# A change to a kernel

A Trainium2 kernel in Tile for eight cores. Each change is traced through the code before it is run; then its result is given, and at the end why.

## The inputs

From the reference program:

~~~python
D_MODEL = 1024
BATCH = 1
SEQ = 2048
DEPTH = 1
D_MIX = D_MODEL
D_LRU = D_MIX // 2
LRU_HEADS = 8
LRU_HEAD_DIM = D_LRU // LRU_HEADS
LRU_CONV = 4
LRU_C = 8.0
D_POOL = D_MIX - D_LRU
POOL_WINDOWS = (2, 4, 8, 16)
POOL_GROUPS = len(POOL_WINDOWS)
POOL_GROUP_DIM = D_POOL // POOL_GROUPS
D_IN = 2 * D_LRU + D_POOL
D_FF = 3 * D_MODEL
FFN_CONV = 3
D_PLE = 256
EPS = 1e-6
kernel_name = 'hybrid_rglru_pool_block'
_drawn_inputs = setup_float32
def setup_float32(seed: int = 0) -> dict:
    key = jax.random.key(0)
    ks = jax.random.split(key, 26)
    f32 = jnp.float32
    def nrm(k, shape, fan_in):
        return jax.random.normal(k, shape, f32) * (fan_in ** -0.5)
    def gain(k, shape):
        return 1.0 + 0.05 * jax.random.normal(k, shape, f32)
    def small(k, shape):
        return 0.02 * jax.random.normal(k, shape, f32)
    a_target = jax.random.uniform(ks[9], (DEPTH, D_LRU), f32, 0.9, 0.999)
    base = a_target ** (1.0 / LRU_C)
    lam = jnp.log(base) - jnp.log1p(-base)
    return {
        'x': jax.random.normal(ks[0], (BATCH, SEQ, D_MODEL), f32),
        'p': jax.random.normal(ks[1], (DEPTH, BATCH, SEQ, D_PLE), f32),
        'g_mix': gain(ks[2], (DEPTH, D_MODEL)),
        'w_in': nrm(ks[3], (DEPTH, D_MODEL, D_IN), D_MODEL),
        'w_conv_lru': nrm(ks[4], (DEPTH, LRU_CONV, D_LRU), LRU_CONV),
        'b_conv_lru': small(ks[5], (DEPTH, D_LRU)),
        'w_a': nrm(ks[6], (DEPTH, LRU_HEADS, LRU_HEAD_DIM, LRU_HEAD_DIM), LRU_HEAD_DIM),
        'b_a': small(ks[7], (DEPTH, D_LRU)),
        'w_x': nrm(ks[8], (DEPTH, LRU_HEADS, LRU_HEAD_DIM, LRU_HEAD_DIM), LRU_HEAD_DIM),
        'b_x': small(ks[10], (DEPTH, D_LRU)),
        'lam': lam,
        'w_pool': nrm(ks[11], (DEPTH, POOL_GROUPS, POOL_GROUP_DIM, POOL_GROUP_DIM), POOL_GROUP_DIM),
        'b_pool': small(ks[12], (DEPTH, D_POOL)),
        'pool_scale': gain(ks[13], (DEPTH, D_POOL)),
        'w_out': nrm(ks[14], (DEPTH, D_MIX, D_MODEL), D_MIX),
        'g_ffn': gain(ks[15], (DEPTH, D_MODEL)),
        'w_up': nrm(ks[16], (DEPTH, D_MODEL, 2 * D_FF), D_MODEL),
        'w_conv_ffn': nrm(ks[17], (DEPTH, FFN_CONV, 2 * D_FF), FFN_CONV),
        'b_conv_ffn': small(ks[18], (DEPTH, 2 * D_FF)),
        'w_down': nrm(ks[19], (DEPTH, D_FF, D_MODEL), D_FF),
        'g_ple': gain(ks[20], (DEPTH, D_MODEL)),
        'w_ple_gate': nrm(ks[21], (DEPTH, D_MODEL, D_MODEL), D_MODEL),
        'b_ple_gate': small(ks[22], (DEPTH, D_MODEL)),
        'w_ple_proj': nrm(ks[23], (DEPTH, D_PLE, D_MODEL), D_PLE),
        'g_final': gain(ks[24], (D_MODEL,)),
    }
def setup_float32(seed=0):
    import zlib
    import numpy as np
    out = dict(_drawn_inputs(seed))
    spreads = {}
    factors = {'b_a': 36.713,
     'b_x': 28.019,
     'b_pool': 4.837,
     'b_conv_ffn': 4.577,
     'g_ple': 8.0,
     'b_ple_gate': 47.963}
    for name, (base, spread) in spreads.items():
        noise = np.random.default_rng([zlib.crc32(name.encode()), seed]).standard_normal(out[name].shape)
        drawn = base * np.exp(spread * noise) if base else spread * noise
        out[name] = __import__('jax').numpy.asarray(drawn.astype(out[name].dtype))
    for name, factor in factors.items():
        out[name] = (out[name] * factor).astype(out[name].dtype)
    return out
def setup_inputs():
    return {k: jnp.asarray(v).astype(jnp.bfloat16) for k, v in setup_float32(0).items()}
~~~

## The kernel

This version passes the check below. Parts that the changes do not touch are left out, as marked.

~~~python
from contextlib import ExitStack
import numpy as np
from concourse import bass, mybir
from concourse.libnrt import (PhysicalAddress, get_dma_mask_from_physical,
                              logical_to_physical_core_id)
from concourse.masks import make_identity
AF = mybir.ActivationFunctionType
ALU = mybir.AluOpType
F32 = mybir.dt.float32
BF16 = mybir.dt.bfloat16
ET = mybir.EngineType
AX = mybir.AxisListType
ALL = ("core_a", "core_b", "hbm")
P = 128
D = 1024
T = 256
HF = 2
J = T + HF
HX = 18
NX = T + HX
W = 512
KD = D // P
FF = 3072
NP = FF // P
EPS = 1e-6
GROUPS = [list(range(8))]
WINDOWS = (2, 4, 8, 16)
def input_shard_spec():
    return {"p": (None, None, ALL, None)}
def _core_tables():
    t = np.zeros((8, 64 + 64 + 80), np.float32)
    for c in range(8):
        t[c, 0] = 1.0 if c > 0 else 0.0
        m = np.array([1.0 if r < c else 0.0 for r in range(8)], np.float32)
        t[c, 8:40] = np.tile(m, 4)
        later = 1.0 - m
        later[0] = 0.0
        t[c, 40:72] = np.tile(later, 4)
        m[0] = 0.0
        t[c, 152:184] = np.tile(m, 4)
        for g, w in enumerate(WINDOWS):
            for j in range(HX):
                tok = c * T - HF + j
                t[c, 80 + g * HX + j] = w / min(max(tok, 0) + 1, w)
    return t
def kernel(tc, ins, outs):
    nc = tc.nc
# ... lines 48 to 56 left out
    NT = tab_np.shape[1]
    tab_d = nc.inline_tensor(tab_np, name="core_tab")
    with ExitStack() as es:
        cst = es.enter_context(tc.sbuf_pool(name="cst", bufs=1))
        wp = es.enter_context(tc.sbuf_pool(name="wp", bufs=7))
        wd = es.enter_context(tc.sbuf_pool(name="wd", bufs=6))
        es.enter_context(tc.manual_schedule(engines={ET.PE, ET.SP}))
        ps = es.enter_context(tc.psum_pool(name="ps", bufs=8))
        front = ExitStack()
        front.enter_context(tc.manual_schedule(engines={ET.Activation, ET.DVE, ET.Pool}))
        def bank(name, dt=F32):
            return ps.tile([P, W if dt == F32 else 2 * W], dt, name=name, tag="bk")
        def wchunk(src2d, c, name, parts=1, hold=False):
            t = wp.tile([P, KD, W], BF16, name=name, tag="w")
            if hold:
                gate_loads(t)
            n = W // parts
            for h in range(parts):
                nc.sync.dma_start(
                    out=t[:, :, h * n:(h + 1) * n],
                    in_=src2d[:, c * W + h * n:c * W + (h + 1) * n].rearrange("(k p) f -> p k f", p=P))
            return t
        xo = cst.tile([P, 2, D], BF16, name="xo")
        xh = cst.tile([P, D], BF16, name="xh")
        tab = cst.tile([P, NT], F32, name="tab")
        wab = cst.tile([P, 2, 4, P], BF16, name="wab")
        stA = cst.tile([P, P], BF16, name="stA")
        stB = cst.tile([P, P], BF16, name="stB")
        warm = cst.tile([P, W], BF16, name="warm")
        eps = cst.tile([P, 1], F32, name="eps")
        dve.memset(eps[:], EPS)
        nc.scalar.preload_act_table_set("natural_log_exp_and_others")
        dve.memset(warm[:], 0.0)
        dve.memset(stA[:], 0.0)
        dve.memset(xh[:], 0.0)
        dve.memset(wab[:], 0.0)
        ident = cst.tile([P, P], BF16, name="ident")
        make_identity(nc, ident[:])
        every = cst.tile([P, 8, 8], F32, name="every")
        exch = ExitStack()
        xcc = exch.enter_context(tc.collective(replica_groups=GROUPS, shared_outs=[every[:]], sems=1))
        for a in range(2):
            nc.sync.dma_start(out=xo[:, a, :], in_=x[0, bass.ds(pid * T + a * P, P), :])
        hoff = (pid_act + 7) % 8 * T + (T - HX)
        nc.scalar.dma_start(out=xh[:HX], in_=x[0, bass.ds(hoff, HX), :])
        w_in = ins["w_in"][0]
        nc.sync.dma_start(
            out=tab[:], in_=tab_d[bass.ds(pid, 1), :].partition_broadcast(P))
        def rows_of(names, t):
            r, at = 0, {}
            for k, eng in names:
                ap = ins[k][0]
                ap = ap.rearrange("k c -> (k c)") if len(ap.shape) == 2 else ap
                m = ap.shape[0] // P
                eng.dma_start(out=t[r:r + m, :], in_=ap.rearrange("(r c) -> r c", c=P))
                at[k] = r
                r += m
            return at, r
        stL = cst.tile([12, P], BF16, name="stL")
        nc.scalar.dma_start(out=stL[0:4], in_=ins["lam"][0].rearrange("(r c) -> r c", c=P))
        nc.scalar.dma_start(out=stL[4:12], in_=ins["g_mix"][0].rearrange("(r c) -> r c", c=P))
        atA, nA = rows_of((("w_conv_lru", nc.sync), ("b_conv_lru", pool),
                           ("b_a", pool), ("b_x", pool)), stA)
        w_lru = wchunk(w_in, 0, "w_lru", 2)
        for q, nm in enumerate(("w_a", "w_x")):
            wv = ins[nm][0].rearrange("(c two) i j -> two i c j", two=2)
            for h in range(2):
                pool.dma_start(out=wab[h * 64:(h + 1) * 64, q, :, h * 64:(h + 1) * 64], in_=wv[h])
        mhalf = cst.tile([P, 5], F32, name="mhalf")
        dve.memset(mhalf[:, :1], -0.5)
        dve.memset(mhalf[:, 1:], -1.0)
        mean1 = cst.tile([P, P], BF16, name="mean1")
        dve.memset(mean1[:], 1.0 / D)
        wps = bank("wps")
        for i in range(8):
            mm(wps[:], warm[:, :P], warm[:], start=True, stop=True)
        w_pl = wchunk(w_in, 2, "w_pl")
        atB, nB = rows_of([(k, nc.sync) for k in ("b_pool", "pool_scale", "g_ffn", "g_ple")], stB)
        wpool = cst.tile([P, 4, P], BF16, name="wpool")
        nc.sync.dma_start(out=wpool[:], in_=ins["w_pool"][0].rearrange("g c d -> c g d"))
        stf = cst.tile([96, 2, P], BF16, name="stf")
        wcf = ins["w_conv_ffn"][0].rearrange("k (r c) -> (k r) c", c=P)
        nc.sync.dma_start(out=stf[0:96, 0, :], in_=wcf[0:96])
        nc.sync.dma_start(out=stf[0:48, 1, :], in_=wcf[96:144])
        nc.sync.dma_start(out=stf[48:96, 1, :], in_=ins["b_conv_ffn"][0].rearrange("(r c) -> r c", c=P))
        w_gt = wchunk(w_in, 1, "w_gt")
        w_out = [wchunk(ins["w_out"][0], c, f"w_out{c}") for c in (0, 1)]
        ptok = cst.tile([P, 2, 256], BF16, name="ptok")
        wproj = cst.tile([P, 2, D], BF16, name="wproj")
        def transpose_cols(src, n, name):
            pst = bank("pst", BF16)
            nc.tensor.transpose(pst[:, :n], src, ident[:n, :n])
            t = cst.tile([P, n], F32, name=name)
            dve.tensor_copy(t[:], pst[:, :n])
            return t
        mxs = ExitStack()
        mx = mxs.enter_context(tc.sbuf_pool(name="mx", bufs=1))
        stat = cst.tile([P, 8], F32, name="stat")
        sm = cst.tile([P, 24, 4], F32, name="sm")
        ab, e, d2, s, s2, q, sp, s4 = (sm[:, i, :] for i in range(8))
        junk = mx.tile([P, D], BF16, name="junk", tag="j1")
        junk2 = mx.tile([P, D], BF16, name="junk2", tag="j2")
        rst = cst.tile([P, 4], F32, name="rst")
        dgr = mx.tile([P, 3, P], BF16, name="dgr")
# ... lines 161 to 163 left out
        dve.scalar_tensor_tensor(junk2[:, X1:], xo[:, 1, X1:], 1.0 / D, xo[:, 1, X1:], ALU.mult, ALU.mult,
                                 accum_out=stat[:, 3:4])
        dve.tensor_scalar(stat[:, 4:5], stat[:, 3:4], EPS, None, ALU.add)
        for i in range(4):
            mm(wps[:], warm[:, :P], warm[:], start=True, stop=True)
        lamT = transpose_cols(stL[:], 12, "lamT")
        for i in range(4):
            mm(wps[:], warm[:, :P], warm[:], start=True, stop=True)
        lam = lamT[:, 0:4]
        dve.tensor_scalar(sp, lam, -1.0, 0.0, ALU.mult, ALU.max)
        act(junk[:], xo[:, 0, :], AF.Square, scale=1.0 / 32, accum_out=stat[:, 0:1])
        act(junk[:, :X1], xo[:, 1, :X1], AF.Square, scale=1.0 / 32, accum_out=stat[:, 2:3])
        act(rst[:, 0:2], stat[:, 0:2], AF.Ln, bias=eps[:])
        act(rst[:, 2:3], stat[:, 2:3], AF.Ln, bias=stat[:, 4:5])
        act(rst[:, 0:2], rst[:, 0:2], AF.Exp, scale=-0.5)
        act(rst[:, 2:3], rst[:, 2:3], AF.Exp, scale=-0.5)
        act(ab, lam, AF.Abs)
        act(e, ab, AF.Exp, scale=-1.0)
        dve.tensor_scalar(dgr[:, 0, :], ident[:], rst[:, 0:1], None, ALU.mult)
        dve.tensor_scalar(dgr[:, 2, :HX], ident[:, :HX], rst[:, 1:2], tab[:, 0:1], ALU.mult, ALU.mult)
        dve.tensor_scalar(dgr[:, 1, :], ident[:], rst[:, 2:3], None, ALU.mult)
        colA = transpose_cols(stA[:], P, "colA")
        def ca_(nm, i=0, n=1):
            return colA[:, atA[nm] + i:atA[nm] + i + n]
        uT = mx.tile([P, KD, NX], BF16, name="uT", tag="uT")
        pts = [bank("ptr") for _ in range(KD)]
        def first_rows(k):
            mm(pts[k][:, HX:HX + P], xo[:, 0, k * P:(k + 1) * P], dgr[:, 0, :], start=True, stop=True,
               skip_group_check=True)
        for k in range(KD - 1):
            first_rows(k)
        for k in range(KD):
            pt_ = pts[k]
            if k == KD - 1:
                first_rows(k)
            sl = slice(k * P, (k + 1) * P)
            mm(pt_[:, HX + P:NX], xo[:, 1, sl], dgr[:, 1, :], start=False, stop=True, skip_group_check=True)
            mm(pt_[:, 0:HX], xh[:, sl], dgr[:, 2, :HX], start=False, stop=True, skip_group_check=True)
            if k % 2 == 0:
                dve.tensor_scalar(uT[:, k, :], pt_[:, :NX], lamT[:, 4 + k:5 + k], None, ALU.mult)
            else:
                act(uT[:, k, :], pt_[:, :NX], AF.Identity, scale=lamT[:, 4 + k:5 + k])
        nc.scalar.preload_act_table_set("exp_and_others")
        half = cst.tile([P, 28], F32, name="half")
        pool.tensor_scalar(half[:], colA[:, atA["w_conv_lru"]:atA["w_conv_lru"] + 28], 0.5, 1.0, ALU.mult, ALU.mult)
        one = 1.0
        pool.tensor_scalar(d2, e, 2.0, one, ALU.add, ALU.mult)
        pool.tensor_tensor(d2, d2, mhalf[:, 1:5], ALU.pow)
        pool.tensor_tensor(s, e, d2, ALU.mult)
        pool.tensor_tensor(s2, s, s, ALU.mult)
        pool.tensor_scalar(q, s2, 1.0 / 13, 1.0 / 11, ALU.mult, ALU.add)
        for c_ in (9, 7, 5, 3, 1):
            pool.tensor_tensor(q, q, s2, ALU.mult)
            pool.tensor_scalar(q, q, 1.0 / c_, one, ALU.add, ALU.mult)
        pool.tensor_tensor(q, q, s, ALU.mult)
        pool.tensor_scalar(q, q, 2.0, one, ALU.mult, ALU.mult)
        pool.tensor_tensor(sp, q, sp, ALU.add)
        pool.tensor_scalar(s4, sp, 4.0, one, ALU.mult, ALU.mult)
        def hc(nm, i):
            o = atA[nm] - atA["w_conv_lru"] + i
            return half[:, o:o + 1]
        def inproj(w, c, lo, name, z=None, ks=range(KD)):
            z = z or bank(name)
            for k in ks:
                mm(z[:, :NX - lo], w[:, k, c * P:(c + 1) * P], uT[:, k, lo:],
                   start=(k == 0), stop=(k == KD - 1))
            return z
        LZ = HX - HF - 3
        NL = NX - LZ
        NZ = NX - 1
        xc = mx.tile([P, 4, J], F32, name="xc")
        xcb = mx.tile([P, 4, J], BF16, name="xcb")
        tg = mx.tile([P, 4, 2, J], F32, name="tg")
        vv = mx.tile([P, 4, J], F32, name="vv")
        vs = mx.tile([P, 4], F32, name="vs")
        av = mx.tile([P, 4, J], F32, name="av")
        a2 = mx.tile([P, 4, J], F32, name="a2")
        tt = mx.tile([P, 4, J], F32, name="tt", tag="tt")
        hh = mx.tile([P, 4, J], F32, name="hh")
        pp = xc
        zp = mx.tile([P, 4, NZ], BF16, name="zp")
        yT = mx.tile([P, KD, J], BF16, name="yT")
        mine = mx.tile([P, 4, 2], F32, name="mine")
        zero = mx.tile([P, J], F32, name="zero")
        wpa = cst.tile([P, 3, 4, P], BF16, name="wpa")
        pool.memset(zero[:], 0.0)
        def conv_act(c, z):
            if c == 0:
                dve.tensor_scalar(xc[:, c, :], z[:, 3:3 + J], hc("w_conv_lru", 12 + c), hc("b_conv_lru", c),
                                  ALU.mult, ALU.add)
                return
            act(xc[:, c, :], z[:, 3:3 + J], AF.Identity, scale=hc("w_conv_lru", 12 + c),
                bias=hc("b_conv_lru", c))
        def conv(*steps):
            for c, k in steps:
                dve.scalar_tensor_tensor(xcb[:, c, :] if k == 2 else xc[:, c, :], zs[c][:, k:k + J],
                                         hc("w_conv_lru", 4 * k + c), xc[:, c, :], ALU.mult, ALU.add)
        def mask_xc(pr):
            m = pr_(xcb, pr)[:, :, 0:HF]
            dve.tensor_scalar(m, m, tab[:, 0:1], None, ALU.mult)
        def gate(c):
            for q_, nm in enumerate(("b_a", "b_x")):
                g = bank("g")
                mm(g[:, :J], wab[:, q_, c, :], xcb[:, c, :], start=True, stop=True)
                act(tg[:, c, q_, :], g[:, :J], AF.Tanh, bias=hc(nm, c))
        def vcol(c):
            dve.scalar_tensor_tensor(vv[:, c, :], tg[:, c, 0, :], 1.0, s4[:, c:c + 1].to_broadcast([P, J]),
                                     ALU.add, ALU.mult, accum_out=vs[:, c:c + 1])
        def pr_(t, pr):
            return t[:, 2 * pr:2 * pr + 2, :]
        def gx(pr):
            return tg[:, 2 * pr:2 * pr + 2, 1, :]
        def pool_in(g, z=None):
            if z is None:
                z = inproj(w_pl, g, 1, "zp")
            if g == 3:
                return z
            act(zp[:, g, :], z[:, :NZ], AF.Identity)
        l1 = mx.tile([P, 4, NZ], BF16, name="l1", tag="l1")
        l2 = mx.tile([P, 3, NZ], BF16, name="l2", tag="l2")
        def pool_sums(g):
            pool.tensor_tensor(l1[:, g, 1:], zp[:, g, 1:], zp[:, g, :NZ - 1], ALU.add)
            if g:
                pool.tensor_tensor(l2[:, g - 1, 3:], l1[:, g, 3:], l1[:, g, 1:NZ - 2], ALU.add)
        def p_scan(c):
            dve.tensor_tensor_scan(pp[:, c, :], av[:, c, :], zero[:], 1.0, ALU.mult, ALU.add)
        zs = [inproj(w_lru, c, LZ, "zl") for c in range(4)]
        for g, w in enumerate(WINDOWS):
            pool.tensor_scalar(wpa[:, 0, g, :], wpool[:, g, :], 1.0 / w, 1.0, ALU.mult, ALU.mult)
            pool.tensor_scalar(wpa[:, 1, g, :], wpool[:, g, :], -1.0, 1.0, ALU.mult, ALU.mult)
        for c in range(3):
            conv_act(c, zs[c])
        conv((0, 0), (0, 1), (1, 0), (0, 2), (1, 1))
        gate(0)
        conv((2, 0), (1, 2), (2, 1))
        conv_act(3, zs[3])
        pool_in(0)
        vcol(0)
        gate(1)
        conv((3, 0), (2, 2), (3, 1))
        vcol(1)
        conv((3, 2),)
        mask_xc(0)
        pool_in(1)
        pool_sums(0)
        pool_sums(1)
        z2 = inproj(w_pl, 2, 1, "zp", None, range(5))
        gate(2)
        inproj(w_pl, 2, 1, "zp", z2, range(5, KD))
        gate(3)
        act(pr_(tt, 0), pr_(vv, 0), AF.Tanh)
        act(pr_(a2, 0), pr_(vv, 0), AF.Exp, scale=-2.0)
        dve.scalar_tensor_tensor(gx(0), gx(0), 1.0, pr_(xcb, 0), ALU.add, ALU.mult)
        vcol(2)
        pst = bank("pst", BF16)
        nc.tensor.transpose(pst[:, 192:192 + nB], stB[:nB], ident[:nB, :nB])
        for i in range(2):
            nc.tensor.transpose(pst[:, 96 * i:96 * i + 96], stf[:, i, :], ident[:96, :96])
        cols = cst.tile([P, 192 + nB], F32, name="cols")
        dve.tensor_copy(cols[:], pst[:, :192 + nB])
        colB = cols[:, 192:192 + nB]
        def cb_(nm, i=0, n=1):
            return colB[:, atB[nm] + i:atB[nm] + i + n]
        bps = sm[:, 12, :]
        vcol(3)
        dve.tensor_copy(zp[:, 2, :], z2[:, :NZ])
        zp3 = pool_in(3)
        mask_xc(1)
        act(pr_(tt, 1), pr_(vv, 1), AF.Tanh)
        act(pr_(a2, 1), pr_(vv, 1), AF.Exp, scale=-2.0)
        dve.tensor_tensor(vs[:], vs[:], vv[:, :, T], ALU.subtract)
        dve.scalar_tensor_tensor(gx(1), gx(1), 1.0, pr_(xcb, 1), ALU.add, ALU.mult)
        dve.tensor_tensor(vs[:], vs[:], vv[:, :, T + 1], ALU.subtract)
        dve.scalar_tensor_tensor(pr_(tt, 0), pr_(a2, 0), 1.0, pr_(tt, 0), ALU.add, ALU.mult)
        dve.tensor_copy(zp[:, 3, :], zp3[:, :NZ])
        dve.scalar_tensor_tensor(pr_(tt, 1), pr_(a2, 1), 1.0, pr_(tt, 1), ALU.add, ALU.mult)
        act(pr_(av, 0), pr_(vv, 0), AF.Exp, scale=-1.0)
        NS = NZ - J + HX
        o = NZ - J
        l3 = mx.tile([P, NS], F32, name="l3", tag="j2")
        lw = mx.tile([P, 2, NZ], BF16, name="lw", tag="j1")
        sbc = mx.tile([P, 4, HX], BF16, name="sbc")
        def small(g, src):
            pool.tensor_tensor(sbc[:, g, :], src[:, o:NS], tab[:, 80 + g * HX:80 + (g + 1) * HX], ALU.mult)
        def third(g, dst):
            pool.tensor_tensor(dst[:, 7:], l2[:, g - 1, 7:], l2[:, g - 1, 3:NZ - 4], ALU.add)
        small(0, l1[:, 0])
        small(1, l2[:, 0])
        pool.tensor_tensor(bps, cb_("b_pool", 0, 4), cb_("pool_scale", 0, 4), ALU.mult)
        pool_sums(2)
        third(2, lw[:, 0])
        small(2, lw[:, 0])
        pool_sums(3)
        third(3, lw[:, 1])
        pool.tensor_tensor(l3[:, 15:NS], lw[:, 1, 15:NS], lw[:, 1, 7:NS - 8], ALU.add)
        small(3, l3)
        yps = [bank("yp") for _ in range(2)]
        hps = {}
        def wo(d, k):
            return w_out[d // 4][:, k, (d % 4) * P:(d % 4 + 1) * P]
        def residual(*ds_):
            for d in ds_:
                hp = hps[d]
                sl = slice(d * P, (d + 1) * P)
                mm(hp[:, 0:HF], xh[:, sl], ident[:, HX - HF:HX], start=True, stop=False,
                   skip_group_check=True)
                for a in range(2):
                    mm(hp[:, HF + a * P:HF + (a + 1) * P], xo[:, a, sl], ident[:], start=False, stop=False,
                       skip_group_check=True)
        def pool_half(ds_, ks):
            for k in ks:
                for d in ds_:
                    mm(hps[d][:, :J], wo(d, 4 + k), yT[:, 4 + k, :], start=False, stop=False,
                       skip_group_check=True)
        def pool_out(g):
            yp = yps[g % 2]
            src = (l1[:, 0], l2[:, 0], lw[:, 0], lw[:, 1])[g]
            mm(yp[:, :J], wpa[:, 1, g, :], zp[:, g, o:], start=True, stop=False, skip_group_check=True)
            for sft in range(0, WINDOWS[g], 8):
                mm(yp[:, HX:J], wpa[:, 0, g, :], src[:, o + HX - sft:NZ - sft], start=False,
                   stop=False, skip_group_check=True)
            mm(yp[:, 0:HX], wpa[:, 0, g, :], sbc[:, g, :], start=False, stop=True, skip_group_check=True)
        def pool_act(g):
            if g == 1:
                dve.tensor_scalar(yT[:, 5, :], yps[1][:, :J], cb_("pool_scale", 1), bps[:, 1:2], ALU.mult, ALU.add)
                return
            act(yT[:, 4 + g, :], yps[g % 2][:, :J], AF.Identity, scale=cb_("pool_scale", g), bias=bps[:, g:g + 1])
        gg = vv
        zg = [inproj(w_gt, c, HX - HF, "zg") for c in (0, 1)]
        pool_out(0)
        pool_out(1)
        zg += [inproj(w_gt, c, HX - HF, "zg") for c in (2, 3)]
        p_scan(0)
        p_scan(1)
        act(mine[:, :, 0], vs[:], AF.Exp, scale=-1.0)
        pool_act(0)
        act(pr_(tt, 0), pr_(tt, 0), AF.Sqrt)
        act(pr_(tt, 1), pr_(tt, 1), AF.Sqrt)
        act(pr_(av, 1), pr_(a2, 1), AF.Sqrt)
        pool_act(1)
        for pr in range(2):
            if pr == 0:
                dve.tensor_tensor(gx(pr), pr_(tt, pr), gx(pr), ALU.mult)
            for c in (2 * pr, 2 * pr + 1):
                if pr == 1:
                    pool.tensor_tensor(tg[:, c, 1, :], tt[:, c, :], tg[:, c, 1, :], ALU.mult)
                dve.tensor_tensor_scan(hh[:, c, :], av[:, c, :], tg[:, c, 1, :], 0.0, ALU.mult, ALU.add)
        dve.tensor_copy(mine[:, :, 1], hh[:, :, T - 1])
        (recv,) = xcc.sems
        xcc.remote_dma_broadcast_einops(
            every[:], mine[:].rearrange("p a b -> p (a b)"), remote_sem=recv,
            repeat="R p f -> S p R f")
        xcc.wait_inc(recv, 16, acquire=[every[:]])
        exch.close()
        for d in (0, 1):
            hps[d] = bank("hp")
        residual(0, 1)
        pool_half((0, 1), (0, 1))
        for c in range(4):
            act(gg[:, c, :], zg[c][:, :J], AF.Gelu_apprx_tanh)
        for g in (2, 3):
            pool_out(g)
            pool_act(g)
        nc.scalar.preload_act_table_set("natural_log_exp_and_others")
        def gated(c):
            dve.tensor_tensor(pp[:, c, :], pp[:, c, :], gg[:, c, :], ALU.mult)
        for c in range(4):
            pool.tensor_tensor(hh[:, c, :], hh[:, c, :], gg[:, c, :], ALU.mult)
        gated(0)
        gated(1)
        p_scan(2)
        p_scan(3)
        ca = mx.tile([P, 4, 8], F32, name="ca")
        ch = mx.tile([P, 4, 8], F32, name="ch")
        co = mx.tile([P, 4, 8], F32, name="co")
# ... lines 439 to 444 left out
        gated(2)
        dve.tensor_tensor(flat(ca[:]), flat(ca[:]), tab[:, 40:72], ALU.add)
        gated(3)
        dve.tensor_tensor_scan(flat(co[:]), flat(ca[:]), flat(ch[:]), 0.0, ALU.mult, ALU.add)
        for c in range(4):
            dve.scalar_tensor_tensor(yT[:, c, :], pp[:, c, :], co[:, c, 7:8], hh[:, c, :],
                                     ALU.mult, ALU.add)
        hT = cst.tile([P, KD, J], BF16, name="hT")
        vT = cst.tile([P, KD, J], BF16, name="vT")
        hg = cst.tile([P, KD, J], BF16, name="hg")
        sq = mx.tile([P, KD, J], BF16, name="sq", tag="dgc")
        for d in (6, 7, 2, 3, 4, 5):
            hps[d] = bank("hp")
        for ds_ in ((2, 3, 4, 5), (6, 7)):
            residual(*ds_)
            pool_half(ds_, (0, 1))
        pool_half(range(KD), (2, 3))
        def sumsq(d):
            mm(ss[:, :J], mean1[:], sq[:, d, :], start=(d == 3), stop=(d == KD - 1))
        def lru_half(d, ks):
            for k in ks:
                mm(hps[d][:, :J], wo(d, k), yT[:, k, :], start=False, stop=(k == 3), skip_group_check=True)
        for d in range(4):
            lru_half(d, (0, 1))
        for d in range(KD):
            hp = hps[d]
            lru_half(d, (2, 3) if d < 4 else range(4))
            if d >= 6:
                act(hT[:, d, :], hp[:, :J], AF.Identity)
            act(sq[:, d, :], hp[:, :J], AF.Square)
            if d in (1, 3, 5):
                pool.tensor_tensor(sq[:, d, :], sq[:, d, :], sq[:, d - 1, :], ALU.add)
                act(hT[:, d, :], hp[:, :J], AF.Identity)
            elif d < 6:
                dve.tensor_copy(hT[:, d, :], hp[:, :J])
            if d == 5:
                dve.tensor_tensor(sq[:, 3, :], sq[:, 3, :], sq[:, 1, :], ALU.add)
            if d >= 1:
                e_ = pool if d - 1 in (0, 2) else dve
                e_.tensor_scalar(hg[:, d - 1, :], hT[:, d - 1, :], cb_("g_ffn", d - 1), 1.0, ALU.mult, ALU.mult)
        dve.tensor_scalar(hg[:, 7, :], hT[:, 7, :], cb_("g_ffn", 7), 1.0, ALU.mult, ALU.mult)
        dve.tensor_tensor(sq[:, 7, :], sq[:, 7, :], sq[:, 6, :], ALU.add)
        dve.tensor_scalar(hg[:, :, 0:HF], hg[:, :, 0:HF], tab[:, 0:1], None, ALU.mult)
        acc = {}
        ss = bank("ss")
        def h1_rows(a, ds_):
            for d in ds_:
                mm(acc[a][d // 4][:, (d % 4) * P:(d % 4 + 1) * P],
                   hT[:, d, HF + a * P:HF + (a + 1) * P], ident[:],
                   start=(d % 4 == 0), stop=False, skip_group_check=True)
        for a in range(2):
            acc[a] = [bank("acc"), bank("acc")]
            h1_rows(a, range(7))
        for d in (3, 5):
# ... lines 499 to 502 left out
        rf = mx.tile([P, J], F32, name="rf")
        rs = cst.tile([P, J], BF16, name="rs")
        act(rf[:], ss[:, :J], AF.Ln, bias=eps[:])
        act(rs[:], rf[:], AF.Exp, scale=-0.5)
        nc.scalar.preload_act_table(AF.Gelu_apprx_tanh)
        front.close()
        def tap(k, i):
            r = k * 48 + i
            return cols[:, r:r + 1]
        def fbias(i):
            return cols[:, 144 + i:145 + i]
        mxs.close()
        fp = es.enter_context(tc.sbuf_pool(name="fp", bufs=1, reuse_waits="tile"))
        hF = fp.tile([P, NP, T], BF16, name="hF")
        w_up, w_down = ins["w_up"][0], ins["w_down"][0]
        bg_bc = cst.tile([P, D], BF16, name="bg_bc")
        gf_bc = cst.tile([P, D], BF16, name="gf_bc")
        def gate_loads(t):
            dve.tensor_copy(t[:, 0, 0:8], every[:, 0, :])
        def down(a, i, lo, n):
            mm(acc[a][lo // W][:, lo % W:lo % W + n], hF[:, i, a * P:(a + 1) * P],
               wdn[i // 4][:, i % 4, lo:lo + n], start=False, stop=(i == NP - 1), skip_group_check=True)
        wdn, wple, og = [], [], []
        pT = fp.tile([P, 2, T], BF16, name="pT")
        proj = cst.tile([P, 2, D], BF16, name="proj")
        def proj_part(j):
            if j == 0:
                ptb = bank("ptb", BF16)
                for k in range(2):
                    for a in range(2):
                        nc.tensor.transpose(ptb[:, k * T + a * P:k * T + (a + 1) * P],
                                            ptok[:, a, k * P:(k + 1) * P], ident[:])
                dve.tensor_copy(pT[:].rearrange("p k t -> p (k t)"), ptb[:, :2 * T])
                return
            a, n = (j - 1) // 2, (j - 1) % 2
            pj = bank("pj")
            for k in range(2):
                mm(pj[:], pT[:, k, a * P:(a + 1) * P], wproj[:, k, n * W:(n + 1) * W],
                   start=(k == 0), stop=(k == 1))
            act(proj[:, a, n * W:(n + 1) * W], pj[:], AF.Identity, scale=0.5)
        LAG = 3
        for i in range(NP):
            if i % 4 == 0:
                wg = wchunk(w_up, i // 4, "wg")
                wv_ = wchunk(w_up, 6 + i // 4, "wv", hold=(i == 0))
                t = wd.tile([P, 4, D], BF16, name="wdn", tag="wdn")
                nc.sync.dma_start(out=t[:], in_=w_down[i * P:(i + 4) * P, :].rearrange(
                    "(k p) f -> p k f", p=P))
                wdn.append(t)
                if i == 0:
                    nc.sync.dma_start(out=ptok[:], in_=ins["p"][0, 0].rearrange("(a q) c -> q a c", q=P))
# ... lines 554 to 556 left out
            for half, w in enumerate((wg, wv_)):
                u = bank("u")
                for k in range(KD):
                    mm(u[:, :J], w[:, k, cs], (vT if i > 1 else hg)[:, k, :], start=(k == 0), stop=(k == KD - 1))
                if i <= 1:
                    us = fp.tile([P, J], F32, name="us", tag="us", bufs=2)
                    dve.tensor_tensor(us[:], u[:, :J], rs[:], ALU.mult)
                    u = us
                if i == 0 and half:
                    for d in range(KD):
                        (dve if d < 4 else pool).tensor_tensor(vT[:, d, :], hg[:, d, :], rs[:], ALU.mult)
                ti = half * NP + i
                t = fp.tile([P, T], F32, name="t", tag=f"t{half}", bufs=3)
# ... lines 570 to 587 left out
        for s_ in range(4):
            og.append(wp.tile([P, KD, W], BF16, name=f"og{s_}", tag="w"))
        st2 = fp.tile([P, 2, 16], F32, name="st2")
# ... lines 591 to 593 left out
        pool.memset(st2[:, :, 4:5], EPS)
        def total(a, lo, n, dst):
            t = st2[:, a, dst:dst + 1]
            dve.tensor_reduce(t, st2[:, a, lo:lo + n + 1], AX.X, ALU.add)
            pool.tensor_tensor(st2[:, a, dst + 1:dst + 2], t, mhalf[:, 0:1], ALU.pow)
        def gate_norm(a, n):
            total(a, 0, n, 10)
        def gate_diag(a):
            dg = fp.tile([P, P], BF16, name="dg", tag="dg", bufs=2)
            dve.tensor_scalar(dg[:], ident[:], st2[:, a, 10:11], st2[:, a, 11:12], ALU.mult, ALU.mult)
            ple[a, "dg"] = dg
        def ple_part(a, j, lo, n):
            if a not in ple:
                hb = fp.tile([P, D], BF16, name="hb", tag="hb", bufs=2)
                jk = fp.tile([P, W], BF16, name="jk", tag="jk", bufs=2)
                qT = fp.tile([P, D], BF16, name="qT", tag="qT", bufs=2)
# ... lines 610 to 618 left out
        def ple_tr(a, lo, n):
            hb, jk, qT, qps = ple[a]
            for k in range(lo // P, (lo + n) // P):
                nc.tensor.transpose(qps[:, k * P:(k + 1) * P], hb[:, k * P:(k + 1) * P], ident[:])
            dve.tensor_copy(qT[:, lo:lo + n], qps[:, lo:lo + n])
        def ple_mm(a, ks, lo, n):
            qT = ple[a][2]
            if (a, "gp", lo) not in ple:
                ple[a, "gp", lo] = bank("gp")
            for k in ks:
                mm(ple[a, "gp", lo][:, :n], qT[:, k * P:(k + 1) * P], wple[lo // W][:, k, lo % W:lo % W + n],
                   start=(k == 0), stop=(k == KD - 1), skip_group_check=True)
        def ple_bias(a, lo, n):
            mm(ple[a, "gp", lo][:, :n], ple[a, "dg"][:], bg_bc[:, lo:lo + n], start=False, stop=True,
               skip_group_check=True)
        def cols_of(t, lo, n):
            return t[lo // W][:, lo % W:lo % W + n]
        def ple_tanh(a, lo, n):
            lt = fp.tile([P, W], BF16, name="lt", tag="lt", bufs=4)
            ple[a, "lt", lo] = lt
            act(lt[:, :n], ple[a, "gp", lo][:, :n], AF.Tanh, scale=st2[:, a, 11:12])
        def ple_tanh_dve(a, lo, n, parts=1):
            lg = fp.tile([P, W], F32, name="lg", tag="lg", bufs=2)
            ple[a, "lt", lo] = lt = fp.tile([P, W], BF16, name="lt", tag="lt", bufs=4)
            for h in range(parts):
                sl = slice(h * n // parts, (h + 1) * n // parts)
                dve.scalar_tensor_tensor(lg[:, sl], ple[a, "gp", lo][:, sl], st2[:, a, 11:12],
                                         bg_bc[:, lo + sl.start:lo + sl.stop], ALU.mult, ALU.add)
                act(lt[:, sl], lg[:, sl], AF.Tanh)
        def ple_add(a, lo, n):
            lt = ple[a, "lt", lo]
            dve.scalar_tensor_tensor(lt[:, :n], lt[:, :n], 1.0, proj[:, a, lo:lo + n], ALU.add, ALU.mult)
        def ple_mul(a, lo, n, off=0):
            lt = ple[a, "lt", lo][:, off:off + n]
            dve.tensor_tensor(lt, lt, proj[:, a, lo + off:lo + off + n], ALU.mult)
        def ple_proj(a, lo, n):
            mm(cols_of(acc[a], lo, n), ident[:], proj[:, a, lo:lo + n], start=False, stop=False,
               skip_group_check=True)
        def ple_acc(a, lo, n):
            lt = ple[a, "lt", lo]
            mm(cols_of(acc[a], lo, n), ident[:], lt[:, :n], start=False, stop=True, skip_group_check=True)
        def ple_acc_dve(a, lo, n):
            h2 = fp.tile([P, W], F32, name="h2", tag="h2", bufs=2)
            ple[a, "h2", lo] = h2
            dve.tensor_tensor(h2[:, :n], cols_of(acc[a], lo, n), ple[a, "lt", lo][:, :n], ALU.add)
        def ple_sq(a, j, lo, n):
            jk = fp.tile([P, W], BF16, name="jq", tag="jq", bufs=2)
            src = ple[a, "h2", lo][:, :n] if (a, "h2", lo) in ple else cols_of(acc[a], lo, n)
            act(jk[:, :n], src, AF.Square, scale=1.0 / 32, accum_out=st2[:, a, 5 + j:6 + j])
        def scaled(a):
            ple[a, "hf"] = hf = fp.tile([P, W], F32, name="hf", tag="hf", bufs=1)
            dve.tensor_tensor(hf[:], acc[a][0][:], gf_bc[:, :W], ALU.mult)
        def finish(a, cc):
            r = st2[:, a, 13:14]
            H = W // 2
            if not a:
                fo = [fp.tile([P, W], BF16, name="fo", tag="fo", bufs=4) for _ in range(2)]
# ... lines 676 to 680 left out
            fo = [fp.tile([P, H], BF16, name=f"fq{n}") for n in range(2)]
            fo.append(fp.tile([P, W], BF16, name="fo", tag="fo", bufs=4))
            for n in range(2):
                dve.tensor_scalar(fo[n][:], ple[a, "hf"][:, n * H:(n + 1) * H], r, None, ALU.mult)
            fs = fp.tile([P, W], BF16, name="fs", tag="fs", bufs=1)
# ... lines 686 to 708 left out
        def slot(a, p0, np_, lo, n):
            return og[2 * a + lo // W][p0:p0 + np_, :, lo % W:lo % W + n]
        with tc.collective(replica_groups=GROUPS, shared_outs=[t[:] for t in og], sems=10) as cc:
# ... lines 712 to 749 left out
            with tc.manual_schedule(engines={ET.Activation, ET.DVE, ET.Pool}):
                N1 = 384
                L = W + N1
# ... lines 753 to 780 left out
~~~

## The check

Each version is built for the chip and then run in the instruction-level simulator with its race detector on. The run must end, and the outputs must be finite and agree with the reference within bounds. A version can fail by a data race, a semaphore race, a deadlock, NaN or inf, wrong values, a read of memory that it has not written, or a refusal by the build. The simulator fills memory that was never written with NaN and refuses most reads of bytes that still belong to an earlier tile. Tile gives a tile its slot at its first write; tiles of one tag take their slots in the order in which the code first writes them, while other ready work may be reordered; a deadlock over slots is found when the kernel is built.

## Change 1, to the kernel above

~~~diff
--- before.py
+++ after.py
@@ -130,7 +130,7 @@
         wps = bank("wps")
         for i in range(8):
             mm(wps[:], warm[:, :P], warm[:], start=True, stop=True)
-        w_pl = wchunk(w_in, 2, "w_pl")
+        w_gt = wchunk(w_in, 1, "w_gt")
         atB, nB = rows_of([(k, nc.sync) for k in ("b_pool", "pool_scale", "g_ffn", "g_ple")], stB)
         wpool = cst.tile([P, 4, P], BF16, name="wpool")
         nc.sync.dma_start(out=wpool[:], in_=ins["w_pool"][0].rearrange("g c d -> c g d"))
@@ -139,7 +139,7 @@
         nc.sync.dma_start(out=stf[0:96, 0, :], in_=wcf[0:96])
         nc.sync.dma_start(out=stf[0:48, 1, :], in_=wcf[96:144])
         nc.sync.dma_start(out=stf[48:96, 1, :], in_=ins["b_conv_ffn"][0].rearrange("(r c) -> r c", c=P))
-        w_gt = wchunk(w_in, 1, "w_gt")
+        w_pl = wchunk(w_in, 2, "w_pl")
         w_out = [wchunk(ins["w_out"][0], c, f"w_out{c}") for c in (0, 1)]
         ptok = cst.tile([P, 2, 256], BF16, name="ptok")
         wproj = cst.tile([P, 2, D], BF16, name="wproj")
@@ -203,7 +203,7 @@
                 dve.tensor_scalar(uT[:, k, :], pt_[:, :NX], lamT[:, 4 + k:5 + k], None, ALU.mult)
             else:
                 act(uT[:, k, :], pt_[:, :NX], AF.Identity, scale=lamT[:, 4 + k:5 + k])
-        nc.scalar.preload_act_table_set("exp_and_others")
+        nc.scalar.preload_act_table(AF.Gelu_apprx_tanh)
         half = cst.tile([P, 28], F32, name="half")
         pool.tensor_scalar(half[:], colA[:, atA["w_conv_lru"]:atA["w_conv_lru"] + 28], 0.5, 1.0, ALU.mult, ALU.mult)
         one = 1.0
@@ -273,46 +273,54 @@
             return t[:, 2 * pr:2 * pr + 2, :]
         def gx(pr):
             return tg[:, 2 * pr:2 * pr + 2, 1, :]
-        def pool_in(g, z=None):
-            if z is None:
-                z = inproj(w_pl, g, 1, "zp")
-            if g == 3:
-                return z
-            act(zp[:, g, :], z[:, :NZ], AF.Identity)
+        def pool_in(g):
+            zp_ps[g] = inproj(w_pl, g, 1, "zp")
+        def pool_copy(g, on_dve=False):
+            if on_dve:
+                dve.tensor_copy(zp[:, g, :], zp_ps[g][:, :NZ])
+            else:
+                act(zp[:, g, :], zp_ps[g][:, :NZ], AF.Identity)
+        zp_ps = {}
         l1 = mx.tile([P, 4, NZ], BF16, name="l1", tag="l1")
         l2 = mx.tile([P, 3, NZ], BF16, name="l2", tag="l2")
-        def pool_sums(g):
-            pool.tensor_tensor(l1[:, g, 1:], zp[:, g, 1:], zp[:, g, :NZ - 1], ALU.add)
-            if g:
-                pool.tensor_tensor(l2[:, g - 1, 3:], l1[:, g, 3:], l1[:, g, 1:NZ - 2], ALU.add)
+        def pair_sum(g, e_):
+            e_.tensor_tensor(l1[:, g, 1:], zp[:, g, 1:], zp[:, g, :NZ - 1], ALU.add)
+        def four_sum(g, e_):
+            e_.tensor_tensor(l2[:, g - 1, 3:], l1[:, g, 3:], l1[:, g, 1:NZ - 2], ALU.add)
         def p_scan(c):
             dve.tensor_tensor_scan(pp[:, c, :], av[:, c, :], zero[:], 1.0, ALU.mult, ALU.add)
         zs = [inproj(w_lru, c, LZ, "zl") for c in range(4)]
         for g, w in enumerate(WINDOWS):
             pool.tensor_scalar(wpa[:, 0, g, :], wpool[:, g, :], 1.0 / w, 1.0, ALU.mult, ALU.mult)
             pool.tensor_scalar(wpa[:, 1, g, :], wpool[:, g, :], -1.0, 1.0, ALU.mult, ALU.mult)
+        gg = wd.tile([P, 4, D], BF16, name="gg", tag="wdn")[:, :, :J]
+        zg = {}
+        def gate_in(c, ks=range(KD)):
+            zg[c] = inproj(w_gt, c, HX - HF, "zg", zg.get(c), ks)
+        def gate_gelu(c):
+            act(gg[:, c, :], zg[c][:, :J], AF.Gelu_apprx_tanh)
         for c in range(3):
             conv_act(c, zs[c])
         conv((0, 0), (0, 1), (1, 0), (0, 2), (1, 1))
         gate(0)
         conv((2, 0), (1, 2), (2, 1))
         conv_act(3, zs[3])
-        pool_in(0)
+        gate_in(0)
         vcol(0)
         gate(1)
         conv((3, 0), (2, 2), (3, 1))
+        gate_gelu(0)
         vcol(1)
         conv((3, 2),)
         mask_xc(0)
-        pool_in(1)
-        pool_sums(0)
-        pool_sums(1)
-        z2 = inproj(w_pl, 2, 1, "zp", None, range(5))
+        gate_in(1)
+        gate_in(2, range(5))
         gate(2)
-        inproj(w_pl, 2, 1, "zp", z2, range(5, KD))
+        gate_in(2, range(5, KD))
         gate(3)
         act(pr_(tt, 0), pr_(vv, 0), AF.Tanh)
-        act(pr_(a2, 0), pr_(vv, 0), AF.Exp, scale=-2.0)
+        gate_gelu(1)
+        gate_gelu(2)
         dve.scalar_tensor_tensor(gx(0), gx(0), 1.0, pr_(xcb, 0), ALU.add, ALU.mult)
         vcol(2)
         pst = bank("pst", BF16)
@@ -325,19 +333,29 @@
         def cb_(nm, i=0, n=1):
             return colB[:, atB[nm] + i:atB[nm] + i + n]
         bps = sm[:, 12, :]
+        pool.tensor_tensor(bps, cb_("b_pool", 0, 4), cb_("pool_scale", 0, 4), ALU.mult)
         vcol(3)
-        dve.tensor_copy(zp[:, 2, :], z2[:, :NZ])
-        zp3 = pool_in(3)
+        gate_in(3)
+        gate_gelu(3)
+        act(pr_(tt, 1), pr_(vv, 1), AF.Tanh)
+        nc.scalar.preload_act_table_set("natural_log_exp_and_others")
+        for g in range(4):
+            pool_in(g)
         mask_xc(1)
-        act(pr_(tt, 1), pr_(vv, 1), AF.Tanh)
-        act(pr_(a2, 1), pr_(vv, 1), AF.Exp, scale=-2.0)
         dve.tensor_tensor(vs[:], vs[:], vv[:, :, T], ALU.subtract)
         dve.scalar_tensor_tensor(gx(1), gx(1), 1.0, pr_(xcb, 1), ALU.add, ALU.mult)
         dve.tensor_tensor(vs[:], vs[:], vv[:, :, T + 1], ALU.subtract)
+        pool_copy(0, True)
+        pair_sum(0, dve)
+        act(pr_(a2, 0), pr_(vv, 0), AF.Exp, scale=-2.0)
+        act(pr_(a2, 1), pr_(vv, 1), AF.Exp, scale=-2.0)
+        act(pr_(av, 0), pr_(vv, 0), AF.Exp, scale=-1.0)
+        pool_copy(1, True)
         dve.scalar_tensor_tensor(pr_(tt, 0), pr_(a2, 0), 1.0, pr_(tt, 0), ALU.add, ALU.mult)
-        dve.tensor_copy(zp[:, 3, :], zp3[:, :NZ])
+        pair_sum(1, dve)
+        four_sum(1, dve)
         dve.scalar_tensor_tensor(pr_(tt, 1), pr_(a2, 1), 1.0, pr_(tt, 1), ALU.add, ALU.mult)
-        act(pr_(av, 0), pr_(vv, 0), AF.Exp, scale=-1.0)
+        pool_copy(2, True)
         NS = NZ - J + HX
         o = NZ - J
         l3 = mx.tile([P, NS], F32, name="l3", tag="j2")
@@ -345,16 +363,24 @@
         sbc = mx.tile([P, 4, HX], BF16, name="sbc")
         def small(g, src):
             pool.tensor_tensor(sbc[:, g, :], src[:, o:NS], tab[:, 80 + g * HX:80 + (g + 1) * HX], ALU.mult)
-        def third(g, dst):
-            pool.tensor_tensor(dst[:, 7:], l2[:, g - 1, 7:], l2[:, g - 1, 3:NZ - 4], ALU.add)
+        def eight_sum(g, lo, hi):
+            pool.tensor_tensor(lw[:, g - 2, lo:hi], l2[:, g - 1, lo:hi], l2[:, g - 1, lo - 4:hi - 4], ALU.add)
         small(0, l1[:, 0])
         small(1, l2[:, 0])
-        pool.tensor_tensor(bps, cb_("b_pool", 0, 4), cb_("pool_scale", 0, 4), ALU.mult)
-        pool_sums(2)
-        third(2, lw[:, 0])
+        pair_sum(2, pool)
+        four_sum(2, pool)
+        eight_sum(2, o, NS)
         small(2, lw[:, 0])
-        pool_sums(3)
-        third(3, lw[:, 1])
+        tiny = cst.tile([P, 1], F32, name="tiny")
+        pool.memset(tiny[:], 1e-30)
+        def root(pr):
+            act(pr_(tt, pr), pr_(tt, pr), AF.Ln, bias=tiny[:])
+            act(pr_(tt, pr), pr_(tt, pr), AF.Exp, scale=0.5)
+        root(0)
+        pool_copy(3)
+        pair_sum(3, pool)
+        four_sum(3, pool)
+        eight_sum(3, 7, NZ)
         pool.tensor_tensor(l3[:, 15:NS], lw[:, 1, 15:NS], lw[:, 1, 7:NS - 8], ALU.add)
         small(3, l3)
         yps = [bank("yp") for _ in range(2)]
@@ -363,7 +389,7 @@
             return w_out[d // 4][:, k, (d % 4) * P:(d % 4 + 1) * P]
         def residual(*ds_):
             for d in ds_:
-                hp = hps[d]
+                hp = hps[d] = bank("hp")
                 sl = slice(d * P, (d + 1) * P)
                 mm(hp[:, 0:HF], xh[:, sl], ident[:, HX - HF:HX], start=True, stop=False,
                    skip_group_check=True)
@@ -377,37 +403,28 @@
                        skip_group_check=True)
         def pool_out(g):
             yp = yps[g % 2]
-            src = (l1[:, 0], l2[:, 0], lw[:, 0], lw[:, 1])[g]
+            src, step = ((l1[:, 0], 2), (l2[:, 0], 4), (l2[:, 1], 4), (lw[:, 1], 8))[g]
             mm(yp[:, :J], wpa[:, 1, g, :], zp[:, g, o:], start=True, stop=False, skip_group_check=True)
-            for sft in range(0, WINDOWS[g], 8):
+            for sft in range(0, WINDOWS[g], step):
                 mm(yp[:, HX:J], wpa[:, 0, g, :], src[:, o + HX - sft:NZ - sft], start=False,
                    stop=False, skip_group_check=True)
             mm(yp[:, 0:HX], wpa[:, 0, g, :], sbc[:, g, :], start=False, stop=True, skip_group_check=True)
         def pool_act(g):
-            if g == 1:
-                dve.tensor_scalar(yT[:, 5, :], yps[1][:, :J], cb_("pool_scale", 1), bps[:, 1:2], ALU.mult, ALU.add)
-                return
             act(yT[:, 4 + g, :], yps[g % 2][:, :J], AF.Identity, scale=cb_("pool_scale", g), bias=bps[:, g:g + 1])
-        gg = vv
-        zg = [inproj(w_gt, c, HX - HF, "zg") for c in (0, 1)]
+        def h_scan(c):
+            dve.tensor_tensor_scan(hh[:, c, :], av[:, c, :], tg[:, c, 1, :], 0.0, ALU.mult, ALU.add)
         pool_out(0)
-        pool_out(1)
-        zg += [inproj(w_gt, c, HX - HF, "zg") for c in (2, 3)]
+        pool_act(0)
         p_scan(0)
-        p_scan(1)
+        dve.tensor_tensor(gx(0), pr_(tt, 0), gx(0), ALU.mult)
+        root(1)
+        h_scan(0)
+        h_scan(1)
+        act(pr_(av, 1), pr_(vv, 1), AF.Exp, scale=-1.0)
         act(mine[:, :, 0], vs[:], AF.Exp, scale=-1.0)
-        pool_act(0)
-        act(pr_(tt, 0), pr_(tt, 0), AF.Sqrt)
-        act(pr_(tt, 1), pr_(tt, 1), AF.Sqrt)
-        act(pr_(av, 1), pr_(a2, 1), AF.Sqrt)
-        pool_act(1)
-        for pr in range(2):
-            if pr == 0:
-                dve.tensor_tensor(gx(pr), pr_(tt, pr), gx(pr), ALU.mult)
-            for c in (2 * pr, 2 * pr + 1):
-                if pr == 1:
-                    pool.tensor_tensor(tg[:, c, 1, :], tt[:, c, :], tg[:, c, 1, :], ALU.mult)
-                dve.tensor_tensor_scan(hh[:, c, :], av[:, c, :], tg[:, c, 1, :], 0.0, ALU.mult, ALU.add)
+        dve.tensor_tensor(gx(1), pr_(tt, 1), gx(1), ALU.mult)
+        h_scan(2)
+        h_scan(3)
         dve.tensor_copy(mine[:, :, 1], hh[:, :, T - 1])
         (recv,) = xcc.sems
         xcc.remote_dma_broadcast_einops(
@@ -415,20 +432,21 @@
             repeat="R p f -> S p R f")
         xcc.wait_inc(recv, 16, acquire=[every[:]])
         exch.close()
-        for d in (0, 1):
-            hps[d] = bank("hp")
-        residual(0, 1)
-        pool_half((0, 1), (0, 1))
-        for c in range(4):
-            act(gg[:, c, :], zg[c][:, :J], AF.Gelu_apprx_tanh)
-        for g in (2, 3):
+        residual(0, 1, 2, 3, 4)
+        pool_half(range(5), (0,))
+        residual(5)
+        pool_half((5,), (0,))
+        for g in (1, 2, 3):
             pool_out(g)
             pool_act(g)
-        nc.scalar.preload_act_table_set("natural_log_exp_and_others")
+            pool_half(range(6), (g,))
+        residual(6, 7)
+        pool_half((6, 7), range(4))
         def gated(c):
             dve.tensor_tensor(pp[:, c, :], pp[:, c, :], gg[:, c, :], ALU.mult)
         for c in range(4):
             pool.tensor_tensor(hh[:, c, :], hh[:, c, :], gg[:, c, :], ALU.mult)
+        p_scan(1)
         gated(0)
         gated(1)
         p_scan(2)
@@ -453,12 +471,6 @@
         vT = cst.tile([P, KD, J], BF16, name="vT")
         hg = cst.tile([P, KD, J], BF16, name="hg")
         sq = mx.tile([P, KD, J], BF16, name="sq", tag="dgc")
-        for d in (6, 7, 2, 3, 4, 5):
-            hps[d] = bank("hp")
-        for ds_ in ((2, 3, 4, 5), (6, 7)):
-            residual(*ds_)
-            pool_half(ds_, (0, 1))
-        pool_half(range(KD), (2, 3))
         def sumsq(d):
             mm(ss[:, :J], mean1[:], sq[:, d, :], start=(d == 3), stop=(d == KD - 1))
         def lru_half(d, ks):
~~~

### Trace

1. Hunks in order.
 - Loads: `w_gt` becomes the second "w" tile in `wp`, `w_pl` the third.
 - Table preload: `exp_and_others` becomes the Gelu set.
 - Front block: `pool_in` only fills a bank and `pool_copy` evacuates it. `pair_sum`/`four_sum` take an engine. `gg` becomes a BF16 slice of a `wd` tile, tag "wdn". Gate projections and gelus move ahead of the pool projections.
 - Middle: `bps` moves up, the ln/exp set is preloaded, Exp calls and copies move.
 - Sums: `eight_sum` takes ranges; `tiny` and `root` are new.
 - Banks: `residual` allocates `hp` itself; `pool_out` has a step per group; `pool_act(1)` goes to ACT.
 - Scans: `h_scan`, and `av` pair 1 by Exp.
 - After the exchange: residuals, pool halves, groups 1 to 3; `p_scan(1)` later; the old `hps` block removed.

2. Weight slots: `wp` has 7. The order is w_lru, w_gt, w_pl, w_out0, w_out1, then wg and wv of i=0: seven tiles without reuse. The i=4 pair needs w_lru and one of w_gt or w_pl, both last read by PE in the front. No front instruction consumes an i=4 tile, so no cycle arises.

3. `gg = wd.tile([P, 4, D], ...)[:, :, :J]`: does it take a slot that `wdn` needs? `wd` has 6 slots of 8 KiB. ACT writes gg first, then wdn for i=0, 4, 8, 12, 16 fill the other five, and i=20 needs a sixth. It gets gg's slot after `gated(3)` and Pool's four products. Both sit in the front and wait on nothing from i=20. SP may stall there, but the tiles it loads earlier serve the steps before it. Lines 570-587 are left out. The slice is 258 of 1024 columns, all written by `gate_gelu(0..3)` before any product reads them.

4. Function tables. Under the Gelu preload ACT runs Identity, Tanh and Gelu. The Trainium skill's ScalarE page says a function missing from the active set gives garbage, but that a compiler pass puts in the needed loads; a miss would therefore cost time. After `preload_act_table_set("natural_log_exp_and_others")` come Exp, Ln, Identity and later Square, and the last Tanh of the front, `pr_(tt, 1)`, is placed before that preload.

5. Dimensions: NX=274, NZ=273, J=258, o=15, NS=33. Does any sum read an unwritten column?
 - `pair_sum` writes l1 from 1; `four_sum` reads l1 from 1 and writes l2 from 3.
 - `eight_sum(2, 15, 33)` reads l2 15:33 and 11:29, and writes lw[0] 15:33, exactly what `small(2)` reads.
 - `eight_sum(3, 7, 273)` reads l2 from 3. l3 reads lw[1] 15:33 and 7:25.
 - All are covered. The narrow lw[0] is a danger only if `pool_out(2)` still reads it.

6. `pool_out`: the output `HX:J` is 240 wide, and the source `33-sft:273-sft` is 240 wide.
 - g=0: l1, shift 0, two taps. g=1: l2[0], shift 0, four taps.
 - g=2: `(l2[:, 1], 4)`, shifts 0 and 4, eight taps. `four_sum(2)` wrote index g-1 = 1, so lw[0] is not read.
 - g=3: lw[1], shifts 0 and 8, sixteen taps; the lowest column, 25, is written.
 - Values agree with the windows.

7. Does `root` reproduce the square root? tt holds (1+exp(-2v))·tanh(v) = 1-exp(-2v), with v=(tanh+1)·s4 and s4 > 0 because `sp` is a softplus. At v=0 the result is exp(0.5·ln 1e-30) = 1e-15, finite. `tiny` is memset on Pool before ACT's first `root`, under the same name. `av` pair 1 was sqrt(exp(-2v)) and is now exp(-v), the same. It reads vv, which gg no longer overwrites.

8. Engine order around `tiny`: can the queues wait in a circle? Pool reaches the memset after `small(2)`, which needs DVE's `pool_copy(2, True)`. That follows DVE's tt pair 1, which needs ACT's a2 for pair 1. ACT issues both a2 Exps and av before `root(0)`. Next `pool_copy(3)` on ACT feeds Pool's `pair_sum(3, pool)`, which stands after the memset. The chain ACT, DVE, Pool, ACT only goes forward.

9. PSUM banks, tag "bk", 8.
 - Up to gate(1): four zl, two g, zg0 and one g make 8. The second g needs a gate(0) bank, freed by its Tanh, earlier on ACT.
 - Middle: zg1, zg2, four g, pst and zg3 make 8. The g banks free by Tanh, zg1 and zg2 by gelu, pst by the cols copy; none waits on later PE work, since `vcol` feeding tt pair 0 needs only gates 0 and 1.
 - Then zp0 to zp3 take freed banks.

10. Do the yps and hp banks overflow? yps[0] is first written in `pool_out(0)`, yps[1] only in `pool_out(1)`, after `residual(0, 1, 2, 3, 4)` and `residual(5)`. Live then: yps[0], six hp, yps[1], which is 8. All four zp banks must be free: three by DVE copies, zp3 by ACT's `pool_copy(3)`, which depends on no hp. `residual(6, 7)` needs both yps back, released by `pool_act(2)` and `pool_act(3)`, whose matmuls PE has already issued. That makes 8 hp, and the later acc and ss use banks freed by the hT copies.

11. Accumulation: each hp has a single `start=True`, on columns 0:2. The PSUM page says that clears the whole bank's bits in the quadrants, so later unflagged writes overwrite and then add. `pool_half` covers g=0 for 0-4 and 5, g=1,2,3 for 0-5, and range(4) for 6,7: each d gets each k once. `gate_in(2)` splits k into 0-4 and 5-7 in one bank through `zg.get(c)`, with start only at k=0; gate(2) between them uses other banks.

12. Scans and operands. `p_scan(0)` writes xc after its conv reads on the same DVE queue, with tracked waits. `p_scan(1)` precedes `gated(1)`. `mine[:, :, 1]` copies hh before Pool multiplies hh, a tracked write-after-read. Both columns of mine are written before the broadcast. gx(0) and gx(1) are multiplied by the roots before their scans. `bps` on Pool reads `cols` after the DVE copy. Pool touches no PSUM: every zp evacuation is on DVE or ACT.

13. Weighing: no fault follows from the printed lines. The riskiest new access is yps[1] joining yps[0] and six hp banks at exactly eight; it closes on `pool_copy(3)`, which frees zp3 independently. Next is gg in the "wdn" slots, closed by its readers all lying in the front. BF16 gg costs little, since yT is BF16. The residual doubt is the table pass and the lines left out. A pass is forecast.

Verdict before the run: it passes the check (chance of passing: 85 in 100).

### Result

The version passed the check.

## Why change 1 passed

A near version read memory that it had not written, or went out of bounds:

~~~text
concourse.bass_interp.WorkerFailure: Worker process crashed during simulation: 1 (exit code 1), 2 (exit code 1), 3 (exit code 1), 4 (exit code 1), 5 (exit code 1), 6 (exit code 1), 7 (exit code 1), 8 (exit code 1)
Worker 1 raised RuntimeError: Attempt to read data for sbuf tensor zp_301 (id: 47) accessed memory that's uninitialized
(The other workers' errors are in this exception's `raised`, and on stderr.)
~~~

From that version to this one:

~~~diff
--- before.py
+++ after.py
@@ -372,4 +372,11 @@
         eight_sum(2, o, NS)
         small(2, lw[:, 0])
+        tiny = cst.tile([P, 1], F32, name="tiny")
+        pool.memset(tiny[:], 1e-30)
+        def root(pr):
+            act(pr_(tt, pr), pr_(tt, pr), AF.Ln, bias=tiny[:])
+            act(pr_(tt, pr), pr_(tt, pr), AF.Exp, scale=0.5)
+        root(0)
+        pool_copy(3)
         pair_sum(3, pool)
         four_sum(3, pool)
@@ -405,13 +412,6 @@
         def pool_act(g):
             act(yT[:, 4 + g, :], yps[g % 2][:, :J], AF.Identity, scale=cb_("pool_scale", g), bias=bps[:, g:g + 1])
-        tiny = cst.tile([P, 1], F32, name="tiny")
-        pool.memset(tiny[:], 1e-30)
-        def root(pr):
-            act(pr_(tt, pr), pr_(tt, pr), AF.Ln, bias=tiny[:])
-            act(pr_(tt, pr), pr_(tt, pr), AF.Exp, scale=0.5)
         def h_scan(c):
             dve.tensor_tensor_scan(hh[:, c, :], av[:, c, :], tg[:, c, 1, :], 0.0, ALU.mult, ALU.add)
-        root(0)
-        pool_copy(3)
         pool_out(0)
         pool_act(0)
~~~

The easiest place to break was the evacuation of pool group 3. The old code wrote that group with `dve.tensor_copy(zp[:, 3, :], zp3[:, :NZ])`, and the change removes it. Its replacement is `pool_copy(3)` on ACT, which must be written before the first reader, `pair_sum(3, pool)`, whose operand is `zp[:, 3, ...]`. In the passing version it stands directly above that line, after `root(0)`.

In the near version the same `root(0)` and `pool_copy(3)` stood further down, just before `pool_out(0)`, so `pair_sum(3, pool)` was traced first. Tile derives a read-after-write dependency from the access history in code order. A read traced before its write has no writer to wait for; the later copy becomes a write that waits for the read. Pool therefore read group 3 of `zp` unwritten, and every worker failed; worker 1 reports "sbuf tensor zp_301 ... uninitialized". The message names the tensor, not the reader; `pair_sum(3, pool)` is the only reader of `zp` traced before its copy in the near version, since groups 0 to 2 are copied above their readers in both versions and `pool_out` comes after every copy.

The rule comes from the code and the message together: under this automatic tracking a consumer must be written after its producer. The definitions of `tiny` and `root` moved up with the call.

On a chip. No chip run of this version is shown, and a pass in the simulator leaves that open.

The trace in hindsight. The forecast was right. Step 8 decided it: it quotes `pool_copy(3)` as feeding `pair_sum(3, pool)` and places the copy first, but it tests only for a circular wait and never says that group 3 of `zp` would otherwise be read unwritten. Step 5 checked l1, l2, lw and l3 columns, and not the `zp` writes that feed l1.

False in step 9: "The second g needs a gate(0) bank, freed by its Tanh". The matmuls of `gate(1)` wait for `conv` steps (0, 2) and (1, 2), which are the last reads of the first two zl banks, so those banks are already free and the eight counted there are not all live. The step's conclusion, that the banks suffice, stands. 

Step 3 left lines 570-587 unseen, which the build and the run settle for this check only, and step 4 rested on the pass that inserts table loads.

To carry over. When a change splits a produce-and-copy helper and moves the copies separately, find for each index the line that copies it and confirm that it stands, in code order, above the first line that reads that index.
